# A change to a kernel

A Trainium2 kernel in Tile. Each change is traced through the code before it is run; then its result is given, and at the end why.

## The inputs

From the reference program:

~~~python
D_MODEL = 1024
BATCH = 1
SEQ = 1024
DEPTH = 1
GRID_W = 64
CTX_LEN = 256
N_MIXERS = 2
N_HY_LAYERS = (DEPTH + N_MIXERS - 1) // N_MIXERS
N_ML_LAYERS = DEPTH // N_MIXERS
EPS = 1e-6
SHORT_W = 3
HY_EMB_BANDS = 16
HY_EMB_DIM = 1 + 2 * HY_EMB_BANDS
HY_FILTER_WIDTH = 64
HY_MAX_DECAY = math.log(1e-2) / 0.3
HY_MIN_DECAY = math.log(1e-2) / 1.5
ML_INNER = 2 * D_MODEL
ML_HEADS = 4
ML_HEAD_DIM = ML_INNER // ML_HEADS
ML_QKV_BLOCK = 4
ML_N_BLOCKS = ML_INNER // ML_QKV_BLOCK
ML_CHUNK = 128
ML_NORM_EPS = 1e-5
FFN_HIDDEN = 2816
kernel_name = 'hyena_mlstm_prefix_dit'
~~~

The reference program's inputs, by name, type and shape:

~~~text
x: float32 [1, 1024, 1024]
c: float32 [1, 1024]
ctx: float32 [1, 256, 1024]
c_ctx: float32 [1024]
mod_w: float32 [1, 1024, 6144]
mod_b: float32 [1, 6144]
norm_g: float32 [1, 2, 1024]
final_g: float32 [1024]
hy_w_in: float32 [1, 1024, 3072]
hy_b_in: float32 [1, 3072]
hy_sc_w: float32 [1, 3, 3072]
hy_sc_b: float32 [1, 3072]
hy_f_w1: float32 [1, 33, 64]
hy_f_b1: float32 [1, 64]
hy_f_w2: float32 [1, 64, 64]
hy_f_b2: float32 [1, 64]
hy_f_w3: float32 [1, 64, 64]
hy_f_b3: float32 [1, 64]
hy_f_wout: float32 [1, 64, 2048]
hy_freq: float32 [1, 64]
hy_bias: float32 [1, 1024]
hy_w_out: float32 [1, 1024, 1024]
hy_b_out: float32 [1, 1024]
ml_w_in: float32 [0, 1024, 4096]
ml_conv_w: float32 [0, 3, 2048]
ml_conv_b: float32 [0, 2048]
ml_wq: float32 [0, 512, 4, 4]
ml_wk: float32 [0, 512, 4, 4]
ml_wv: float32 [0, 512, 4, 4]
ml_w_gate: float32 [0, 6144, 16]
ml_b_gate: float32 [0, 16]
ml_norm_w: float32 [0, 2048]
ml_skip: float32 [0, 2048]
ml_w_down: float32 [0, 2048, 1024]
ffn_w_up: float32 [1, 1024, 5632]
ffn_conv_w: float32 [1, 3, 3, 2816]
ffn_conv_b: float32 [1, 2816]
ffn_w_down: float32 [1, 2816, 1024]
~~~

## The kernel

This version passes the check below. Parts that the changes do not touch are left out, as marked.

~~~python
import math
from contextlib import ExitStack
import numpy as np
import concourse.bass as bass
import concourse.tile as tile
from concourse import mybir
from concourse._compat import with_exitstack
F32 = mybir.dt.float32
F32R = mybir.dt.float32r
AF = mybir.ActivationFunctionType
ALU = mybir.AluOpType
PSUM = bass.MemoryType.PSUM
DRAM = bass.MemoryType.DRAM
L = 1024
D = 1024
NF = 2048
FH = 2816
NHT = FH // 128
# ... lines 19 to 39 left out
class Kern:
    def __init__(self, ctx, tc, a):
        self.ctx, self.tc, self.nc, self.a = ctx, tc, tc.nc, a
    def pool(self, name, **kw):
        return self.ctx.enter_context(self.tc.tile_pool(name=name, **kw))
    def mm3(self, out, lh, ll, rh, rl, start, stop, **kw):
        mm = self.nc.tensor.matmul
        mm(out=out, lhsT=lh, rhs=rh, start=start, stop=False, **kw)
        mm(out=out, lhsT=lh, rhs=rl, start=False, stop=False, **kw)
        mm(out=out, lhsT=ll, rhs=rh, start=False, stop=stop, **kw)
    def split(self, hi, lo, src):
        self.nc.scalar.activation(out=hi, in_=src, func=AF.Copy)
        self.nc.vector.tensor_tensor(out=lo, in0=src, in1=hi.bitcast(F32), op=ALU.subtract)
    def bank(self, tag, name):
        pool = self.ps if tag == "mm" else self.pa
        return pool.tile([128, 512], F32, tag=tag, name=name, bufs=4)
    def run(self):
        nc, a, tc = self.nc, self.a, self.tc
        self.cp = self.pool("cp", bufs=1)
        self.wp = self.pool("wp", bufs=2)
        self.hp = self.pool("hp", bufs=1)
        self.xp = self.pool("xp", bufs=1)
        self.ps = self.pool("ps", bufs=4, space=PSUM)
        self.pas = self.ctx.enter_context(ExitStack())
        self.pa = self.pas.enter_context(self.tc.tile_pool(name="pa", bufs=4, space=PSUM))
        self.dr = self.pool("dr", bufs=1, space=DRAM)
        self.consts()
        self.wplan()
        with ExitStack() as s1:
            self.fp = s1.enter_context(tc.tile_pool(name="fp", bufs=2))
            s2 = s1.enter_context(ExitStack())
            self.sp = s2.enter_context(tc.tile_pool(name="sp", bufs=1))
            self.filter_loads()
            self.more_consts()
            self.first_loads()
            self.filter_mlp()
            self.mods_start(1, DV1)
            self.first_pre(0)
            self.mods_start(0, DV0)
            self.wsplit(1)
            self.hT, self.q = {}, {}
            with tc.high_priority():
                self.first_norm(0)
            self.wsplit(2)
            self.first_pre(1)
# ... lines 85 to 91 stand in the diff
            self.main = self.main_gen()
            self.weave(s1, s2)
            self.qsplit(0, 4, 8)
            for cp in range(2, 4):
                self.opmm(0, 0, cp)
                self.qsplit(1, 4 * cp - 8, 4 * cp - 4)
        self.fp = None
        self.op = self.pool("op", bufs=1)
        self.outproj()
        with ExitStack() as s:
            self.pas.close()
            self.pc = s.enter_context(tc.tile_pool(name="pc", bufs=2, space=PSUM))
# ... lines 104 to 106 left out
    def xtile(self, i, shape, name):
        return self.xp.tile(shape, F32, tag=f"x{i}", name=name)
    def weave(self, s1, s2):
        def switch():
            s2.close()
            self.np_ = s1.enter_context(self.tc.tile_pool(name="np", bufs=1))
# ... lines 113 to 125 left out
        for i, (name, t0, tm, t1) in enumerate(PLAN):
            n = make[name][0]
            for k in range(n):
                f = 2 * (k + 1) / n
                ev.append((t0 + (tm - t0) * f if f < 1 else tm + (t1 - tm) * (f - 1), i, k, name))
        ev.sort()
        gens, m = {}, 0
        for t, _, k, name in ev:
            while m < 26 and m < t - 1e-9:
                next(self.main)
                m += 1
            if name not in gens:
                gens[name] = make[name][1]()
            next(gens[name])
        for _ in self.main:
            pass
        for g in gens.values():
# ... lines 143 to 149 stand in the diff
        nc.scalar.activation(out=self.scl, in_=self.cvec, func=AF.Silu)
        self.mshift = {ch: cp.tile([128, KT], F32, name=f"mod{ch}") for ch in (0, 1, 3, 4)}
        self.invn = cp.tile([128, KT], F32, name="invn")
        dr = self.dr
        self.dk = dr.tile([16, 128, D], F32, name="dk")
        self.kd = dr.tile([16, 128, D], F32, name="kd")
        self.dz = [dr.tile([16, 128, 512], F32, name=f"dz{h}") for h in range(2)]
        self.dd = [dr.tile([16, 128, 512], F32, name=f"dd{h}") for h in range(2)]
        self.du = dr.tile([NHT, 128, L], F32, name="du")
        self.dx = dr.tile([8, 128, D], F32, name="dx")
        self.dg = [dr.tile([128, D], F32, name=f"dg{i}") for i in range(2)]
    def vec(self, name, shape, eng):
        t = self.cp.tile(shape, F32, name="v_" + name)
        eng.dma_start(out=t, in_=self.a[name])
        return t
    def more_consts(self):
        nc, a, cp = self.nc, self.a, self.cp
# ... lines 167 to 172 left out
        self.cw = self.vec("ffn_conv_w", [128, NHT, 9], nc.gpsimd)
        self.cb = self.vec("ffn_conv_b", [128, NHT], nc.gpsimd)
    def htile(self, k, th, hl, name, dt=F32R):
        return self.hp.tile([128, 512], dt, tag=f"h{hl}{k}_{th}", name=name)
    def ftile(self, tag, name, dt=F32, bufs=3):
        if tag in ("h", "l"):
            bufs = 4
        return self.fp.tile([128, 512], dt, tag=tag, name=name, bufs=bufs)
    def rp(self, name):
        return self.fp.tile([128, D], F32, tag="rp", name=name, bufs=4)
    def filter_loads(self):
        nc, a, sp = self.nc, self.a, self.sp
        fw = self.fp.tile([128, 512], F32, tag="az", name="fw", bufs=1)
        nc.vector.memset(fw, 0.0)
# ... lines 187 to 193 stand in the diff
            nc.scalar.dma_start(out=self.fv[64 * h:64 * h + 64], in_=a["f_vec"])
        for i, n in ((1, "hy_f_w2"), (2, "hy_f_w3")):
            for h in range(2):
                pr = slice(64 * h, 64 * h + 64)
                nc.gpsimd.dma_start(out=self.fw[i][pr, pr], in_=a[n])
    def filter_late(self):
        nc, a, sp = self.nc, self.a, self.sp
        self.woh = sp.tile([128, D], F32R, name="woh")
        self.wol = sp.tile([128, D], F32R, name="wol")
        self.split(self.woh, self.wol, self.wo)
        self.delta = sp.tile([128, D], F32, tag="delta", name="delta")
        nc.sync.dma_start(out=self.delta, in_=a["k_delta"].broadcast_to([128, D]))
        self.tneg = sp.tile([128, 16], F32, name="tneg")
# ... lines 207 to 211 left out
    def filter_mlp(self):
        nc, a, sp = self.nc, self.a, self.sp
        fv = self.fv
        self.s_h = sp.tile([128, 16, 128], F32R, name="s_h")
        self.s_l = sp.tile([128, 16, 128], F32R, name="s_l")
        zero = sp.tile([64, 1024], F32, tag="kacc", name="zero")
# ... lines 218 to 222 left out
        fb = self.cp.tile([128, 3], F32, name="fb")
        nc.vector.tensor_scalar(out=fb, in0=fv[:, 0:3], scalar1=fv[:, 3:4], scalar2=None, op0=ALU.mult)
        cur = [self.pos[hf][0:66] for hf in range(2)]
        for ly, w in enumerate(self.fw):
            for hf in range(2):
                p = self.bank("ax", f"mlp{hf}{ly}")
# ... lines 229 to 240 left out
        for hf in range(2):
            hv = cur[hf].rearrange("p (n i s) -> p n i s", n=8, i=16)
            for g in range(2):
                pr = slice(64 * g, 64 * g + 64)
                o = 64 * g + 32 * hf
                dh = self.s_h[pr, :, o:o + 32].rearrange("p i (n s) -> p n i s", n=8)
# ... lines 247 to 249 left out
    def mod_gen(self, ch, tags):
        nc, a = self.nc, self.a
        acc = self.rp(f"macc{ch}") if self.fp else self.op.tile([128, D], F32, tag="bc0", name=f"macc{ch}")
        for kt in range(KT):
# ... lines 254 to 290 left out
    def mods_start(self, ch, dv):
        nc = self.nc
        ps = [self.bank("mm", f"ms{ch}{h}") for h in range(2)]
        acc = [self.ftile("hl"[h], f"msa{ch}{h}") for h in range(2)]
# ... lines 295 to 298 left out
        for kt in range(KT):
# ... lines 300 to 312 left out
        for h in range(2):
            for j in range(4):
                js = slice(j * 128, j * 128 + 128)
                nc.tensor.matmul(out=p[:, h * 4 + j:h * 4 + j + 1], lhsT=acc[h][:, js], rhs=self.ones[:, 0:1], start=True, stop=True)
        self.mod_fin(ch, p)
    def rstd(self, ss, n, name):
        nc, cp = self.nc, self.cp
        v = cp.tile([128, n], F32, tag="rs_v", name=name + "v", bufs=2)
        nc.vector.tensor_scalar(out=v, in0=ss, scalar1=1.0 / D, scalar2=EPS, op0=ALU.mult, op1=ALU.add)
        r = cp.tile([128, n], F32, tag="rs_r", name=name + "r", bufs=2)
        nc.scalar.activation(out=r, in_=v, func=AF.Sqrt)
        nc.vector.reciprocal(out=r, in_=r)
        t = cp.tile([128, n], F32, tag="rs_t", name=name + "t", bufs=2)
        nc.vector.tensor_tensor(out=t, in0=r, in1=r, op=ALU.mult)
        nc.vector.tensor_tensor(out=t, in0=t, in1=v, op=ALU.mult)
        nc.vector.tensor_scalar(out=t, in0=t, scalar1=-0.5, scalar2=1.5, op0=ALU.mult, op1=ALU.add)
        nc.vector.tensor_tensor(out=r, in0=r, in1=t, op=ALU.mult)
        return r
    def norm_pre(self, xs, junk, name, mid=None):
        nc, cp = self.nc, self.cp
        ss = cp.tile([128, len(xs)], F32, tag="ss", name=name + "ss", bufs=2)
        for j, (x, _) in enumerate(xs):
# ... lines 335 to 338 left out
        for j, (x, xn) in enumerate(xs):
# ... lines 340 to 343 left out
    def norm_T(self, xs, g, sh, dst, tmpf, name):
        nc = self.nc
        for kt in range(KT):
# ... lines 347 to 354 left out
            hl = dst(kt)
            if hl:
                self.split(*hl, t)
    def first_loads(self):
# ... lines 359 to 365 left out
        for step in ORDER:
# ... lines 367 to 371 left out
            else:
                _, ch, k0, k1 = step
                for kt in range(k0, k1):
                    for h in range(2):
                        w = self.htile(n // 4, n % 4 // 2, "hl"[n % 2], f"mw{ch}_{kt}{h}", F32)
# ... lines 377 to 385 left out
    def first_norm(self, th):
        nc, a = self.nc, self.a
        xt = self.xin[th * 4:th * 4 + 4]
        def dst(kt):
# ... lines 390 to 405 left out
    def kern_gen(self, hf):
# ... lines 407 to 409 left out
        acc = self.kacc
        def s0(it, d):
# ... lines 412 to 417 left out
        def s1(it, d):
# ... lines 419 to 428 left out
            if i == 0:
# ... lines 430 to 435 left out
                pc = self.bank("ax", f"pc{hf}")
# ... lines 437 to 449 left out
        def s3(it, d):
            i, hf = it
            o = self.ftile("o", f"ko{i}{hf}")
            nc.scalar.activation(out=o, in_=d["p2"], func=AF.Copy)
            nc.sync.dma_start(out=self.dk[:, i * 8:i * 8 + 8, hf * 512:hf * 512 + 512], in_=o)
        yield from self.pipe(list(zip(OFF["k"], (s0, s1, s2, m2, s3))), [(i, hf) for i in range(15, -1, -1)])
# ... lines 456 to 459 left out
    def kspec_gen(self, hf):
        nc = self.nc
        cs = slice(hf * 512, hf * 512 + 512)
        pair = {}
        def ld(k2, d):
            if k2 % 2 == 0:
                pair[k2] = pair[k2 + 1] = r = self.rp(f"kr{k2}{hf}").rearrange("p (k c) -> p k c", k=2)
                nc.sync.dma_start(out=r, in_=self.dk[k2:k2 + 2, :, cs].rearrange("k p c -> p k c"))
        def lb(k2, d):
            d["bm"] = self.bmat("k_b", k2)
        def s1(k2, d):
            h = self.ftile("h", f"krh{k2}{hf}", F32R)
            l = self.ftile("l", f"krl{k2}{hf}", F32R)
            self.split(h, l, pair[k2][:, k2 % 2])
            d["hl"] = h, l
        def m1(k2, d):
            d["p"] = p = self.bank("ax", f"ks{k2}{hf}")
            self.mm3(p, *d["bm"], *d["hl"], True, True)
        def s2(k2, d):
            o = self.ftile("o", f"kso{k2}{hf}")
            nc.scalar.activation(out=o, in_=d["p"], func=AF.Copy)
            nc.sync.dma_start(out=self.kd[k2, :, cs], in_=o)
        yield from self.pipe(list(zip(OFF["s"], (ld, lb, s1, m1, s2))), range(16))
    def wplan(self):
        a = self.a
        seq = []
        for ct in range(8):
            seq += [(f"in{8 + ct}", a["hy_w_in"][8 + ct], None), (f"in{16 + ct}", a["hy_w_in"][16 + ct], None)]
# ... lines 488 to 494 stand in the diff
            name, src, cp = self.wseq[len(self.wraw)]
            raw = self.wp.tile([128, D], F32, tag="raw", name="wr" + name, bufs=2)
            nc.sync.dma_start(out=raw if cp is None else raw.rearrange("p (a b) -> p a b", a=2), in_=src)
            self.wraw.append(raw)
    def wsplit(self, n):
        nc = self.nc
        while len(self.wspl) < min(n, len(self.wseq)):
            i = len(self.wspl)
# ... lines 503 to 515 stand in the diff
                self.split(h, l, raw)
            else:
                for b in range(2):
                    bs = slice(b * 512, b * 512 + 512)
                    sc = self.invn[:, 2 * cp + b:2 * cp + b + 1]
                    nc.scalar.activation(out=h[:, bs], in_=raw[:, bs], func=AF.Copy, scale=sc)
                    nc.vector.scalar_tensor_tensor(out=l[:, bs], in0=raw[:, bs], scalar=sc, in1=h[:, bs].bitcast(F32), op0=ALU.mult, op1=ALU.subtract)
            self.wspl.append((h, l))
    def wnext(self, name):
        i = self.wi
        self.wi += 1
        assert self.wseq[i][0] == name, (self.wseq[i][0], name)
        self.wsplit(i + 1)
        self.wload(i + 3)
        self.wsplit(i + 2)
        return self.wspl[i]
    def proj(self, name, tags=("mm", "mm")):
        return self.projs([name], tags)[0]
    def projs(self, names, tags=("mm", "mm")):
        w = [self.wnext(n) for n in names]
        ps = [[self.bank(tags[h], f"{n}p{h}") for h in range(2)] for n in names]
        for h in range(2):
            for kt in range(KT):
                ks = slice(kt * 128, kt * 128 + 128)
                rh, rl = self.hT[kt, h]
                for p, (wh, wl) in zip(ps, w):
                    self.mm3(p[h], wh[:, ks], wl[:, ks], rh, rl, kt == 0, kt == KT - 1)
        return ps
    def inproj(self, ct, out, ps=None):
        nc = self.nc
        ps = ps or self.proj(f"in{ct}")
        pad = self.pads[self.npad % 2]
        self.npad += 1
        for h in range(2):
            nc.scalar.activation(out=pad[:, 1 + h * 512:513 + h * 512], in_=ps[h], func=AF.Identity, bias=self.b_in[:, ct:ct + 1])
# ... lines 551 to 555 left out
    def main_gen(self):
# ... lines 557 to 559 left out
        for ct in range(8):
            ps = self.projs([f"in{8 + ct}", f"in{16 + ct}"]) if ct == 0 else (None, None)
            x1 = self.xtile(2, [128, L], f"x1_{ct}")
# ... lines 563 to 582 left out
        for cp in range(2):
# ... lines 584 to 586 left out
    def zfft_a(self, hf):
# ... lines 588 to 590 left out
        def s0(q, d):
# ... lines 592 to 594 left out
        def s1(q, d):
# ... lines 596 to 613 left out
    def zfft_b(self, hf):
# ... lines 615 to 646 left out
        def s1(k2, d):
# ... lines 648 to 679 left out
    def gate_gen(self, hf):
# ... lines 681 to 685 left out
        def s0(ip, d):
# ... lines 687 to 689 left out
        def s1(ip, d):
# ... lines 691 to 721 left out
    def qsplit(self, th, c0, c1):
        nc, q = self.nc, self.q
        ts = slice(th * 512, th * 512 + 512)
        for ct in range(c0, c1):
# ... lines 726 to 730 left out
            self.split(h, l, x)
            q[ct, th] = (h, l)
    def opmm(self, th, dh, cp):
        if cp == 0:
            self.ops = [self.bank("mm" if dh == 0 else "ax", f"op{th}{dh}{j}") for j in range(4)]
        wh, wl = self.wnext(f"o{th}{dh}{cp}")
        for b in range(2):
            ct = 2 * cp + b
            bs = slice(b * 512, b * 512 + 512)
            qh, ql = self.q[ct, th]
            for j in range(4):
                js = slice(j * 128, j * 128 + 128)
                self.mm3(self.ops[j], qh[:, js], ql[:, js], wh[:, bs], wl[:, bs], ct == 0, ct == KT - 1)
    def outproj(self):
# ... lines 745 to 749 left out
        nc.vector.tensor_tensor(out=g1b, in0=g1b, in1=g1, op=ALU.mult)
        self.x1 = [self.xtile(t, [128, D], f"x1o_{t}") for t in range(8)]
        for th in range(2):
            x1 = self.x1[th * 4:th * 4 + 4]
            def load(j):
                t = th * 4 + j
                nc.sync.dma_start(out=x1[j], in_=a["x"][t * 128:t * 128 + 128])
                nc.vector.tensor_tensor(out=x1[j], in0=x1[j], in1=g1b, op=ALU.add)
            def evac(j, dh):
                ds = slice(dh * 512, dh * 512 + 512)
                t = op.tile([128, 512], F32, tag="ot", name=f"ot{th}{dh}{j}", bufs=2)
                nc.vector.tensor_tensor(out=t, in0=ps[j], in1=g1[:, ds], op=ALU.mult)
                nc.vector.tensor_tensor(out=x1[j][:, ds], in0=x1[j][:, ds], in1=t, op=ALU.add)
            if th:
                for cp in range(4):
                    self.opmm(th, 0, cp)
# ... lines 766 to 771 stand in the diff
                evac(cp, 0)
            ps = self.ops
            for j in range(4):
                evac(j, 1)
            for j in range(4):
                nc.sync.dma_start(out=self.dx[th * 4 + j], in_=x1[j])
            xn = [op.tile([128, D], F32, tag=f"xn{j}", name=f"xn{th}{j}") for j in range(4)]
            xs = [(x1[j], xn[j]) for j in range(4)]
            self.norm_pre(xs, lambda: op.tile([128, D], F32, tag="junk", name="junk2"), f"n2{th}")
            if th == 0:
                self.braw = [self.xtile(j, [128, 2, 512], f"braw{j}") for j in range(4)]
                self.B = {}
# ... lines 784 to 789 stand in the diff
        return self.braw[kt % 4][:, kt // 4]
    def braw1(self, name):
# ... lines 792 to 798 stand in the diff
        self.B[("11", "21")[kt // 4], kt % 4] = (h, l)
        return h, l
# ... lines 801 to 820 stand in the diff
            return
        raws = []
        for n, i in (("g", NHT + b), ("a", b)):
            r = self.wp.tile([128, D], F32, tag="raw", name=f"wru{n}{b}", bufs=2)
# ... lines 825 to 830 stand in the diff
            return
        self.up_load(b)
        g, a = self.upraw.pop(b)
        lo, hi = slice(0, 512), slice(512, 1024)
        A = {}
        def hl(which, h, l, src, eng):
            nc.scalar.activation(out=h, in_=src, func=AF.Copy)
            eng.tensor_tensor(out=l, in0=src, in1=h.bitcast(F32), op=ALU.subtract)
            for i, w in enumerate(which):
                A[w] = h[:, i * 512:i * 512 + 512], l[:, i * 512:i * 512 + 512]
# ... lines 841 to 847 stand in the diff
        tt(out=s12[:, hi], in0=s12[:, lo], in1=g[:, lo], op=ALU.subtract)
        tt(out=s43[:, hi], in0=g[:, lo], in1=a[:, lo], op=ALU.subtract)
        tt(out=s43[:, lo], in0=g[:, hi], in1=s12[:, hi], op=ALU.subtract)
        h, l = (op.tile([128, D], F32R, tag=f"xn{i}", name=f"s12{x}{b}") for i, x in enumerate("hl"))
        hl(("S1", "S2"), h, l, s12, nc.vector)
        h, l = (op.tile([128, D], F32R, tag=f"xn{2 + i}", name=f"s43{x}{b}") for i, x in enumerate("hl"))
        hl(("S4", "S3"), h, l, s43, nc.gpsimd)
# ... lines 855 to 1015 stand in the diff
def _r12(x):
    m, e = np.frexp(x)
    return np.ldexp(np.rint(m * 4096.0) / 4096.0, e)
def _hilo(x):
    hi = _r12(x)
    lo = _r12(x - hi)
    return hi.astype(np.float32), lo.astype(np.float32)
def _constants():
    p = np.arange(128)
    n2, n1s = p // 4, p % 4
    A = np.zeros((128, 128))
    for k2 in range(16):
        for s in range(8):
            m, ri = s // 2, s % 2
            ang = 2 * np.pi * ((n2 * k2) % 32) / 32
            if k2 == 0:
                col = np.ones(128) if ri == 0 else (-1.0) ** n2
            else:
                col = np.cos(ang) if ri == 0 else -np.sin(ang)
            A[:, k2 * 8 + s] = col * (n1s == m)
    Az = np.concatenate([A[0:64], A[0:64]])
    n1 = np.arange(64)
    k1 = np.arange(64)
    B = np.zeros((16, 128, 128))
    Bi = np.zeros((16, 128, 128))
    for k2 in range(1, 16):
        th = 2 * np.pi * ((n1[:, None] * (k2 + 32 * k1)[None, :]) % NF) / NF
        c, s = np.cos(th), np.sin(th)
        B[k2, 0::2, :64] = c
        B[k2, 1::2, :64] = s
        B[k2, 0::2, 64:] = -s
        B[k2, 1::2, 64:] = c
        Bi[k2, :64, 0::2] = c.T
        Bi[k2, 64:, 0::2] = -s.T
# ... lines 1050 to 1053 left out
    th = 2 * np.pi * ((n1[:, None] * k[None, :]) % NF) / NF
# ... lines 1055 to 1087 left out
    time = 4 * i[None, :] + n1s[:, None] + 64 * n2[:, None]
# ... lines 1089 to 1094 left out
    bh, bl = _hilo(B)
# ... lines 1096 to 1155 left out
~~~

## The check

Each version is built for the chip and then run in the instruction-level simulator with its race detector on. The run must end, and the outputs must be finite and agree with the reference within bounds. A version can fail by a data race, a semaphore race, a deadlock, NaN or inf, wrong values, a read of memory that it has not written, or a refusal by the build. The simulator fills memory that was never written with NaN and refuses most reads of bytes that still belong to an earlier tile. Tile gives a tile its slot at its first write; tiles of one tag take their slots in the order in which the code first writes them, while other ready work may be reordered; a deadlock over slots is found when the kernel is built.

## Change 1, to the kernel above

~~~diff
--- before.py
+++ after.py
@@ -85,7 +85,7 @@
             self.first_norm(1)
             self.filter_late()
             self.kern0 = self.kern_gen(0)
-            self.pads = [self.xtile(i, [128, L + 2], f"pad{i}") for i in range(2)]
+            self.pads = [self.xtile(i, [128, L + 32], f"pad{i}")[:, 0:L + 2] for i in range(2)]
             for p in self.pads:
                 nc.vector.memset(p[:, 0:1], 0.0)
                 nc.vector.memset(p[:, L + 1:L + 2], 0.0)
@@ -143,7 +143,7 @@
             assert next(g, None) is None
     def consts(self):
         nc, a, cp = self.nc, self.a, self.cp
-        self.ones = cp.tile([128, 128], F32, name="ones")
+        self.ones = cp.tile([128, 136], F32, name="ones")[:, 0:128]
         nc.vector.memset(self.ones, 1.0)
         self.cvec = self.vec("c", [128, KT], nc.sync)
         self.scl = cp.tile([128, KT], F32, name="scl")
@@ -187,7 +187,7 @@
         self.fw = [fw[0:66 if i == 0 else 128, 128 * i:128 * i + 128] for i in range(3)]
         pos = self.rp("pos")
         self.pos = [pos[:, h * 512:h * 512 + 512] for h in range(2)]
-        self.fv = sp.tile([128, 4], F32, name="fv")
+        self.fv = sp.tile([128, 32], F32, name="fv")[:, 0:4]
         for h in range(2):
             nc.sync.dma_start(out=self.pos[h][0:66], in_=a["k_pos"][:, h * 512:h * 512 + 512])
             nc.scalar.dma_start(out=self.fw[0][33 * h:33 * h + 33, 64 * h:64 * h + 64], in_=a["hy_f_w1"])
@@ -488,7 +488,7 @@
         seq += [(f"in{ct}", a["hy_w_in"][ct], None) for ct in range(8)]
         wo = a["hy_w_out"].rearrange("(j a p) d -> j p a d", a=2, p=128)
         seq += [(f"o{th}{dh}{cp}", wo[cp][:, :, dh * 512:dh * 512 + 512], cp) for th in range(2) for dh in range(2) for cp in range(4)]
-        self.wseq, self.wraw, self.wspl, self.wi, self.uspl = seq, [], [], 0, []
+        self.wseq, self.wraw, self.wspl, self.wi = seq, [], [], 0
     def wload(self, n):
         nc = self.nc
         while len(self.wraw) < min(n, len(self.wseq)):
@@ -503,13 +503,6 @@
             self.wload(i + 1)
             name, _, cp = self.wseq[i]
             raw = self.wraw[i]
-            if name in self.late:
-                i = self.late[name]
-                hl = tuple([self.htile(2 * i + b, 0, hl, f"w{hl}{name}{b}") for b in range(2)] for hl in "hl")
-                for b in range(2):
-                    self.split(hl[0][b], hl[1][b], raw[:, b * 512:b * 512 + 512])
-                self.wspl.append(hl)
-                continue
             h = self.wp.tile([128, D], F32R, tag="wh", name="wh" + name, bufs=2)
             l = self.wp.tile([128, D], F32R, tag="wl", name="wl" + name, bufs=2)
             if cp is None:
@@ -766,6 +759,8 @@
                     load(cp)
             ps = self.ops
             for cp in range(4):
+                if th == 1 and cp == 2:
+                    self.up_classic()
                 self.opmm(th, 1, cp)
                 if th == 0:
                     load(cp)
@@ -784,6 +779,8 @@
             else:
                 t = [op.tile([128, 2, 512], F32, tag=f"bc{j}", name=f"b12_{j}") for j in range(2)]
                 self.b12 = [t[j // 2][:, j % 2] for j in range(4)]
+                self.b22s = [op.tile([128, 512], F32, tag=("nt", "ot")[j // 2], name=f"b22_{j}", bufs=2) for j in range(4)]
+                self.tsum = {}
             self.norm_T(xs, self.mshift[4], self.mshift[3], self.b0 if th == 0 else self.b1, self.braw0 if th == 0 else self.braw1, f"n2{th}")
     def braw0(self, name):
         kt = int(name[-1])
@@ -792,7 +789,7 @@
         kt = int(name[-1])
         if kt < 4:
             return self.b12[kt]
-        self.b22 = self.op.tile([128, 512], F32, tag="nt", name=name, bufs=2)
+        self.b22 = self.b22s[kt % 4]
         return self.b22
     def b0(self, kt):
         h, l = (self.op.tile([128, 512], F32R, tag=f"h2{x}{kt}", name=f"b{x}{kt}") for x in "hl")
@@ -801,20 +798,23 @@
     def b1(self, kt):
         nc, j = self.nc, kt % 4
         r, b12 = self.braw[j], self.b12[j]
-        def put(which, out, in0, in1, k, th):
+        def keep(which, src, k, th):
+            h, l = (self.htile(k, th, x, f"t{which}{x}{j}") for x in "hl")
+            self.split(h, l, src)
+            self.B[which, j] = (h, l)
+        def sub(out, in0, in1):
             nc.vector.tensor_tensor(out=out, in0=in0, in1=in1, op=ALU.subtract)
-            h, l = (self.htile(k, th, x, f"t{which}{x}{j}") for x in "hl")
-            self.split(h, l, out)
-            self.B[f"T{which}", j] = (h, l)
         if kt < 4:
-            put(1, r[:, 0], b12, r[:, 0], j, 0)
+            keep("12", b12, 4 + j, 1)
             return None
+        b22 = self.b22
         hl = self.xp.tile([128, 2, 512], F32R, tag=f"x{kt}", name=f"b22hl{j}")
         self.B["22", j] = (hl[:, 0], hl[:, 1])
-        self.split(hl[:, 0], hl[:, 1], self.b22)
-        put(2, r[:, 0], self.b22, r[:, 0], 4 + j, 0)
-        put(3, b12, self.b22, b12, j, 1)
-        put(4, r[:, 1], r[:, 1], r[:, 0], 4 + j, 1)
+        self.split(hl[:, 0], hl[:, 1], b22)
+        self.tsum[1, j] = lambda: (sub(r[:, 0], b12, r[:, 0]), keep("T1", r[:, 0], j, 0))
+        self.tsum[2, j] = lambda: (sub(r[:, 0], b22, r[:, 0]), keep("T2", r[:, 0], j, 1))
+        self.tsum[3, j] = lambda: (sub(b12, b22, b12), keep("T3", b12, 4 + j, 1))
+        self.tsum[4, 3 - j] = lambda: (sub(r[:, 1], r[:, 1], r[:, 0]), keep("T4", r[:, 1], 4 + j, 0))
         return None
     def up_load(self, b):
         if b >= NHT:
@@ -825,6 +825,20 @@
             self.nc.sync.dma_start(out=r, in_=self.a["ffn_w_up"][i])
             raws.append(r)
         self.upraw[b] = raws
+    def up_classic(self):
+        self.upraw, self.A = {}, {}
+        self.up_load(0)
+        g, a = self.upraw.pop(0)
+        gh = self.wp.tile([128, D], F32R, tag="wh", name="gh0", bufs=2)
+        gl = self.wp.tile([128, D], F32R, tag="wl", name="gl0", bufs=2)
+        self.split(gh, gl, g)
+        A = self.A[0] = {}
+        for i in range(2):
+            s = slice(i * 512, i * 512 + 512)
+            h, l = (self.htile(4 + i, 0, x, f"ac{x}{i}") for x in "hl")
+            self.split(h, l, a[:, s])
+            A[f"A1{i + 1}"] = gh[:, s], gl[:, s]
+            A[f"A2{i + 1}"] = h, l
     def up_prep(self, b):
         nc, op = self.nc, self.op
         if b >= NHT:
@@ -841,7 +855,7 @@
         gh = self.wp.tile([128, D], F32R, tag="wh", name=f"gh{b}", bufs=2)
         gl = self.wp.tile([128, D], F32R, tag="wl", name=f"gl{b}", bufs=2)
         hl(("A11", "A12"), gh, gl, g, nc.vector)
-        s12 = self.xtile(2, [128, D], f"s12_{b}")
+        s12 = self.xtile(2, [128, D], f"s12_{b}") if b > 1 else op.tile([128, D], F32, tag="junk", name="s12_1")
         s43 = self.xtile(3, [128, D], f"s43_{b}")
         tt = nc.gpsimd.tensor_tensor
         tt(out=s12[:, lo], in0=a[:, lo], in1=a[:, hi], op=ALU.add)
@@ -855,161 +869,313 @@
         h, l = (op.tile([128, 512], F32R, tag=t, name=f"a22{x}{b}", bufs=2) for t, x in (("ot", "h"), ("nt", "l")))
         hl(("A22",), h, l, a[:, hi], nc.gpsimd)
         self.A[b] = A
-    def up_mm(self, b, out, wa, wb, start, stop):
+    def up_mm(self, b, out, wa, wb, start=False, stop=True):
         ah, al = self.A[b][wa]
         for j in range(4):
             js = slice(j * 128, j * 128 + 128)
             bh, bl = self.B[wb, j]
             self.mm3(out, ah[:, js], al[:, js], bh, bl, start and j == 0, stop and j == 3, skip_group_check=not start)
+    def up_half(self, pad, at, h):
+        nc = self.nc
+        ps = [self.bank("mm", f"uc{r}{h}") for r in range(2)]
+        for r, p in enumerate(ps):
+            for k in range(2):
+                self.up_mm(0, p, f"A{r + 1}{k + 1}", f"{k + 1}{h + 1}", k == 0)
+        nc.scalar.activation(out=pad[:, 1 + 8 * h:9 + 8 * h, 1:65], in_=ps[0].rearrange("p (r c) -> p r c", r=8), func=AF.Copy)
+        nc.scalar.activation(out=at[:, h * 512:h * 512 + 512], in_=ps[1], func=AF.Copy)
+    def up_tail(self, b, pad, at):
+        nc = self.nc
+        acc = self.pc.tile([128, L], F32, tag="acc", name=f"facc{b}", bufs=2)
+        av = acc.rearrange("p (r c) -> p r c", r=16)
+        nc.scalar.activation(out=av, in_=pad[:, 1:17, 1:65], func=AF.Identity, scale=self.cw[:, b, 4:5], bias=self.cb[:, b:b + 1])
+        for i in range(9):
+            if i == 4:
+                continue
+            dy, dx = divmod(i, 3)
+            nc.vector.scalar_tensor_tensor(out=av, in0=pad[:, dy:dy + 16, dx:dx + 64], scalar=self.cw[:, b, i:i + 1], in1=av, op0=ALU.mult, op1=ALU.add)
+        s = self.xtile(0, [128, L], f"fs{b}")
+        nc.scalar.activation(out=s, in_=acc, func=AF.Silu)
+        nc.vector.tensor_tensor(out=s, in0=at, in1=s, op=ALU.mult)
+        nc.sync.dma_start(out=self.du[b], in_=s)
+        self.A.pop(b)
     def ffn_up(self):
         nc, op = self.nc, self.op
-        pads = [op.tile([128, 18, 66], F32, name=f"fpad{i}", tag=f"fpad{i}") for i in range(2)]
-        for p in pads:
+        pads = []
+        for i in range(2):
+            p = op.tile([128, 1216], F32, name=f"fpad{i}", tag=f"fpad{i}")
             nc.gpsimd.memset(p, 0.0)
-        self.upraw, self.A = {}, {}
-        s0, tail = {}, {}
+            pads.append(p[:, 0:18 * 66].rearrange("p (r c) -> p r c", r=18))
+        s0, at, x = {}, {}, {}
         mods = self.mod_gen(5, None)
-        self.up_prep(0)
-        for b in range(NHT + 1):
+        at[0] = op.tile([128, D], F32, tag="macc", name="at0")
+        def p1(b):
+            s0[b] = self.bank("mm", f"s0_{b}")
+            self.up_mm(b, s0[b], "A11", "11", True)
+            x[b] = self.bank("mm", f"ux{b}")
+            nc.scalar.activation(out=x[b], in_=s0[b], func=AF.Copy)
+        def p2(b):
+            self.up_mm(b, x[b], "A12", "21")
+            nc.scalar.activation(out=pads[b % 2][:, 1:9, 1:65], in_=x.pop(b).rearrange("p (r c) -> p r c", r=8), func=AF.Copy)
+        def p4(b):
+            self.up_mm(b, s0[b], "A22", "T4")
+            nc.scalar.activation(out=at[b][:, 0:512], in_=s0.pop(b), func=AF.Copy)
+        self.up_half(pads[0], at[0], 0)
+        self.up_prep(1)
+        p1(1)
+        p2(1)
+        for k in sorted(self.tsum):
+            self.tsum[k]()
+        self.up_half(pads[0], at[0], 1)
+        for b in range(1, NHT + 1):
             if b < NHT:
                 self.up_prep(b + 1)
-                if b == NHT - 1:
-                    self.down_plan()
-                    self.wsplit(self.wi + 2)
-                    self.usplit(2)
-                s0[b] = self.bank("mm", f"s0_{b}")
-                self.up_mm(b, s0[b], "A11", "11", True, True)
-                x = self.bank("mm", f"ux{b}")
-                nc.scalar.activation(out=x, in_=s0[b], func=AF.Copy)
-            if b:
-                self.up_mm(b - 1, s0[b - 1], "A22", "T4", False, True)
-                tail.pop(b - 1)()
+                if b > 1:
+                    p1(b)
+            if b > 1:
+                p4(b - 1)
+            self.up_tail(b - 1, pads[(b - 1) % 2], at.pop(b - 1))
             if b == NHT:
                 break
             pad = pads[b % 2]
-            pv = pad[:, 1:17, 1:65]
             z = self.bank("mm", f"uz{b}")
             pu = op.tile([128, 2, 512], F32, tag="junk", name=f"pu{b}")
             p5, u2 = pu[:, 0], pu[:, 1]
-            at = op.tile([128, D], F32, tag="macc", name=f"at{b}") if b % 2 else self.xtile(1, [128, D], f"at{b}")
-            self.up_mm(b, z, "S1", "T1", True, True)
+            at[b] = self.xtile(1, [128, D], f"at{b}") if b % 2 else op.tile([128, D], F32, tag="macc", name=f"at{b}")
+            self.up_mm(b, z, "S1", "T1", True)
             nc.scalar.activation(out=p5, in_=z, func=AF.Copy)
-            self.up_mm(b, s0[b], "S2", "T2", False, True)
+            self.up_mm(b, s0[b], "S2", "T2")
             nc.scalar.activation(out=u2, in_=s0[b], func=AF.Copy)
-            self.up_mm(b, x, "A12", "21", False, True)
-            nc.scalar.activation(out=pad[:, 1:9, 1:65], in_=x.rearrange("p (r c) -> p r c", r=8), func=AF.Copy)
-            self.up_mm(b, z, "S4", "22", False, True)
+            if b == NHT - 1:
+                self.down_start()
+            if b > 1:
+                p2(b)
+            self.up_mm(b, z, "S4", "22")
             nc.vector.tensor_tensor(out=pad[:, 9:17, 1:65], in0=z.rearrange("p (r c) -> p r c", r=8), in1=u2.rearrange("p (r c) -> p r c", r=8), op=ALU.add)
-            self.up_mm(b, s0[b], "S3", "T3", False, True)
-            nc.vector.tensor_tensor(out=at[:, 512:1024], in0=s0[b], in1=p5, op=ALU.add)
-            def finish(b=b, pad=pad, pv=pv, at=at):
-                nc.scalar.activation(out=at[:, 0:512], in_=s0.pop(b), func=AF.Copy)
-                acc = self.pc.tile([128, L], F32, tag="acc", name=f"facc{b}", bufs=2)
-                av = acc.rearrange("p (r c) -> p r c", r=16)
-                nc.scalar.activation(out=av, in_=pv, func=AF.Identity, scale=self.cw[:, b, 4:5], bias=self.cb[:, b:b + 1])
-                for i in range(9):
-                    if i == 4:
-                        continue
-                    dy, dx = divmod(i, 3)
-                    nc.vector.scalar_tensor_tensor(out=av, in0=pad[:, dy:dy + 16, dx:dx + 64], scalar=self.cw[:, b, i:i + 1], in1=av, op0=ALU.mult, op1=ALU.add)
-                s = self.xtile(0, [128, L], f"fs{b}")
-                nc.scalar.activation(out=s, in_=acc, func=AF.Silu)
-                nc.vector.tensor_tensor(out=s, in0=at, in1=s, op=ALU.mult)
-                nc.sync.dma_start(out=self.du[b], in_=s)
-                self.A.pop(b)
-            tail[b] = finish
+            self.up_mm(b, s0[b], "S3", "T3")
+            nc.vector.tensor_tensor(out=at[b][:, 512:1024], in0=s0[b], in1=p5, op=ALU.add)
             if b >= 2:
                 next(mods, None)
-    def usplit(self, n):
+    def down_start(self):
+        NK = NHT // 2
+        P = lambda p, k0, k1: [(p, k) for k in range(k0, k1)]
+        def mix(a, b):
+            r, i = [], 0
+            for n, x in enumerate(a):
+                r.append(x)
+                while i < len(b) and i * len(a) < (n + 1) * len(b):
+                    r.append(b[i])
+                    i += 1
+            return r
+        self.dseq = (P(1, 0, 5) + mix(P(2, 0, 8), P(1, 5, NK)) + P(2, 8, NK) + P(6, 0, 2) + mix(P(5, 0, 9), P(6, 2, NK)) + P(5, 9, NK)
+                     + P(7, 0, 2) + mix(P(3, 0, NK), P(7, 2, 7)) + P(7, 7, NK) + P(4, 0, NK))
+        self.pseq = []
+        for p, k in self.dseq:
+            for x in [(5, k)] * (p == 6) + [(p, k)]:
+                if x not in self.pseq:
+                    self.pseq.append(x)
+        assert len(self.pseq) == len(self.dseq) == 7 * NK and len(set(self.dseq)) == 7 * NK
+        self.draw, self.dhl, self.cache, self.ring, self.slot = {}, {}, {}, 0, 0
+        op = self.op
+        tags = [f"h2{x}{k}" for k in range(8) for x in "hl"]
+        cache = [lambda n, t=t: op.tile([128, 512], F32, tag=t, name=n) for t in tags]
+        self.cacheb = {}
+        def wide(n, i):
+            if i % 2 == 0:
+                self.cacheb[i // 2] = op.tile([128, D], F32, tag=f"xn{i // 2}", name=n)
+            return self.cacheb[i // 2][:, i % 2 * 512:i % 2 * 512 + 512]
+        self.cachef = cache + [lambda n, i=i: wide(n, i) for i in range(6)]
+        for n in range(7):
+            self.down_load(n)
+        for n in range(4):
+            self.down_prep(n)
+    def rtile(self, name, last):
+        kinds = ("raw", "wh", "wl", "raw", "wh", "wl", "xn3") + (() if last else (4, 5, 6, 7))
+        k = kinds[self.ring % len(kinds)]
+        self.ring += 1
+        if isinstance(k, int):
+            return self.xtile(k, [128, D], name)
+        if k == "xn3":
+            return self.op.tile([128, D], F32, tag=k, name=name)
+        return self.wp.tile([128, D], F32, tag=k, name=name, bufs=2)
+    def down_load(self, n):
+        if n >= len(self.pseq):
+            return
         nc = self.nc
-        while len(self.uspl) < min(n, 2 * NHT):
-            th, kt = divmod(len(self.uspl), NHT)
-            ur = self.op.tile([128, 512], F32, tag="nt", name=f"ur{th}{kt}", bufs=2)
-            nc.sync.dma_start(out=ur, in_=self.du[kt, :, th * 512:th * 512 + 512])
-            h = self.htile(kt % 8, 1, "h", f"uh{th}{kt}")
-            l = self.htile(kt % 8, 1, "l", f"ul{th}{kt}")
-            self.split(h, l, ur)
-            self.uspl.append((h, l))
-    def down_plan(self):
-        a = self.a
-        LAST = 4
-        for i in range(2 * LAST):
-            self.late[f"d{i // LAST}{NHT - LAST + i % LAST}"] = i % LAST
-        self.wseq += [(f"d{th}{kt}", a["ffn_w_down"][kt * 128:kt * 128 + 128], None) for th in range(2) for kt in range(NHT)]
+        p, k = self.pseq[n]
+        K = k + NHT // 2
+        w, u = self.a["ffn_w_down"], self.du
+        lo, hi = slice(0, 512), slice(512, 1024)
+        def ld(t, sl, src):
+            nc.sync.dma_start(out=t[:, sl], in_=src)
+        def wr(kk, sl):
+            return w[kk * 128:kk * 128 + 128, sl]
+        full = slice(0, 1024)
+        plan = {
+            1: [[(lo, u[k][:, lo]), (hi, wr(k, lo))]],
+            2: [[(lo, u[K][:, lo]), (hi, wr(K, lo))]],
+            5: [[(full, u[k])], [(full, wr(k, full))], [(lo, u[K][:, hi]), (hi, wr(K, hi))]],
+            6: [],
+            7: [[(full, u[k])], [(lo, wr(k, hi)), (hi, wr(K, hi))]],
+            3: [[(lo, u[K][:, lo]), (hi, wr(K, hi))]],
+            4: [[(lo, u[K][:, hi]), (hi, wr(K, lo))]],
+        }[p]
+        r = []
+        for i, parts in enumerate(plan):
+            t = self.rtile(f"dr{p}_{k}_{i}", p == 4)
+            for sl, src in parts:
+                ld(t, sl, src)
+            r.append((t[:, lo], t[:, hi]))
+        self.draw[p, k] = r
+    def down_prep(self, n):
+        if n >= len(self.pseq):
+            return
+        nc = self.nc
+        p, k = self.pseq[n]
+        r = self.draw.pop((p, k))
+        vt, gt = nc.vector.tensor_tensor, nc.gpsimd.tensor_tensor
+        if p in (1, 2):
+            a, b = r[0]
+        elif p == 5:
+            (a11, a21), (b11, b12), (a22, b22) = r
+            gt(out=a21, in0=a21, in1=a22, op=ALU.add)
+            gt(out=b12, in0=b12, in1=b11, op=ALU.subtract)
+            a, b = a21, b12
+            ca, cb = (self.cachef[2 * k + i](f"c{i}_{k}") for i in range(2))
+            self.cache[k] = ca, cb
+        elif p == 6:
+            a, b = self.cache[k]
+        elif p == 7:
+            (a11, a21), (b12, b22) = r
+            gt(out=a11, in0=a11, in1=a21, op=ALU.subtract)
+            gt(out=b22, in0=b22, in1=b12, op=ALU.subtract)
+            a, b = a11, b22
+        elif p == 3:
+            a, b = r[0]
+            vt(out=a, in0=a, in1=self.cache[k][0], op=ALU.subtract)
+        else:
+            a, b = r[0]
+            gt(out=b, in0=b, in1=self.cache[k][1], op=ALU.subtract)
+        hl = []
+        for src in (a, b):
+            i = self.slot % 16
+            self.slot += 1
+            g, i = divmod(i, 4)
+            kt, th = ((i, 0), (i, 1), (4 + i, 1), (4 + i, 0))[g]
+            h, l = (self.htile(kt, th, x, f"d{x}{p}_{k}_{len(hl)}") for x in "hl")
+            self.split(h, l, src)
+            hl.append((h, l))
+        if p == 5:
+            vt(out=ca, in0=a, in1=a11, op=ALU.subtract)
+            vt(out=cb, in0=b22, in1=b, op=ALU.subtract)
+        self.dhl[p, k] = hl
+    def down_mm(self, n, js=range(4)):
+        p, k = self.dseq[n]
+        (ah, al), (bh, bl) = self.dhl[p, k]
+        bank = self.bA if p in (1, 6, 7, 4) else self.bB
+        first = p in (1, 2, 5) and k == 0
+        for j in js:
+            c = slice(j * 128, j * 128 + 128)
+            self.mm3(bank[j], ah[:, c], al[:, c], bh, bl, first, k == NHT // 2 - 1, skip_group_check=p not in (1, 2, 5))
     def ffn_down(self):
         nc, a, op = self.nc, self.a, self.op
+        vt, gt = nc.vector.tensor_tensor, nc.gpsimd.tensor_tensor
         g2 = self.g2
-        self.x1 = [self.xtile(t, [128, D], f"x1r_{t}") for t in range(8)]
+        lo, hi = slice(0, 512), slice(512, 1024)
+        NK = NHT // 2
+        self.bA = [self.bank("mm", f"dA{j}") for j in range(4)]
+        self.bB = [self.bank("ax", f"dB{j}") for j in range(4)]
+        self.x1, self.ssf = {}, {}
+        def resid(t):
+            self.x1[t] = self.xtile(t, [128, D], f"x1r_{t}")
+            nc.sync.dma_start(out=self.x1[t], in_=self.dx[t])
+        def four(tags, name):
+            r = []
+            for t in tags:
+                w = op.tile([128, 1216 if t[0] == "f" else D], F32, tag=t, name=name + t)
+                r += [w[:, lo], w[:, hi]]
+            return r
         fg = op.tile([128, D], F32, tag="bc1", name="fg")
         nc.sync.dma_start(out=fg, in_=a["final_g"].broadcast_to([128, D]))
+        N = len(self.dseq)
         LAST = 4
-        for th in range(2):
-            ps = [[self.bank("mm" if dh == 0 else "ax", f"dn{th}{j}{dh}") for dh in range(2)] for j in range(4)]
-            def mms(j, kts, dhs=(0, 1)):
-                js = slice(j * 128, j * 128 + 128)
-                for dh in dhs:
-                    for kt, uh, ul, wh, wl in kts:
-                        self.mm3(ps[j][dh], uh[:, js], ul[:, js], wh[dh], wl[dh], kt == 0, kt == NHT - 1)
-            group = []
-            for kt in range(NHT):
-                if 10 <= kt < 14:
-                    t = th * 4 + kt - 10
-                    nc.sync.dma_start(out=self.x1[t], in_=self.dx[t])
-                wh, wl = self.wnext(f"d{th}{kt}")
-                if not isinstance(wh, list):
-                    wh, wl = ([w[:, dh * 512:dh * 512 + 512] for dh in range(2)] for w in (wh, wl))
-                self.usplit(th * NHT + kt + 3)
-                uh, ul = self.uspl[th * NHT + kt]
-                group.append((kt, uh, ul, wh, wl))
-                if (th and kt == 0) or kt >= NHT - LAST:
-                    continue
-                if kt == 0:
-                    for dh in (1, 0):
-                        for j in range(4):
-                            mms(j, group, (dh,))
-                else:
-                    for j in range(4):
-                        mms(j, group)
-                group = []
-            if th == 0:
-                self.wsplit(self.wi + 2)
-            for j in range(4):
-                mms(j, group)
-                self.finish(th, j, ps[j], g2, fg)
-    late = {}
-    def finish(self, th, j, ps, g2, fg):
-        nc, op = self.nc, self.op
-        n = f"{th}{j}"
-        t = th * 4 + j
-        y = op.tile([128, D], F32, tag=f"xn{j % 2}", name="y" + n)
-        ss = op.tile([128, 2], F32, tag="ss2", name="ssf" + n, bufs=2)
-        jk = op.tile([128, D], F32, tag="junk", name="jk" + n)
-        halves = [slice(0, 512), slice(512, 1024)]
-        last = th == 1 and j >= 2
-        yf = y
-        if last and j == 3:
-            yf = op.tile([128, D], F32, tag="macc", name="yf")
-        for dh, ds in enumerate(halves):
-            nc.vector.tensor_tensor(out=y[:, ds], in0=ps[dh], in1=g2[:, ds], op=ALU.mult)
-            nc.vector.tensor_tensor(out=y[:, ds], in0=y[:, ds], in1=self.x1[t][:, ds], op=ALU.add)
-            nc.scalar.activation(out=jk[:, ds], in_=y[:, ds], func=AF.Square, accum_out=ss[:, dh:dh + 1])
-            if last:
-                nc.vector.tensor_tensor(out=yf[:, ds], in0=y[:, ds], in1=fg[:, ds], op=ALU.mult)
-        s1 = op.tile([128, 1], F32, tag="ss1", name="sst" + n, bufs=2)
-        nc.vector.tensor_tensor(out=s1, in0=ss[:, 0:1], in1=ss[:, 1:2], op=ALU.add)
-        r = self.rstd(s1, 1, "rf" + n)
-        o = op.tile([128, D], F32, tag=f"xn{2 + j % 2}", name="of" + n)
-        dst = self.a["out"][t * 128:t * 128 + 128]
-        if last:
-            for dh, ds in enumerate(halves):
-                if j == 3 and dh == 0:
-                    nc.vector.tensor_scalar(out=o[:, ds], in0=yf[:, ds], scalar1=r, scalar2=None, op0=ALU.mult)
-                else:
-                    nc.scalar.activation(out=o[:, ds], in_=yf[:, ds], func=AF.Copy, scale=r)
-                nc.sync.dma_start(out=dst[:, ds], in_=o[:, ds])
-        else:
-            nc.vector.scalar_tensor_tensor(out=o, in0=y, scalar=r, in1=fg, op0=ALU.mult, op1=ALU.mult)
-            nc.sync.dma_start(out=dst, in_=o)
+        for n in range(N - LAST):
+            self.down_load(n + 7)
+            self.down_prep(n + 4)
+            p, k = self.dseq[n]
+            if (p, k) == (1, 4):
+                for t in range(4):
+                    resid(t)
+            if (p, k) == (7, NK - 2):
+                for t in range(4, 8):
+                    resid(t)
+            self.down_mm(n)
+            if k < NK - 1:
+                continue
+            if p == 1:
+                p1 = four(("fpad0", "fpad1"), "p1")
+                for j in range(4):
+                    nc.scalar.activation(out=p1[j], in_=self.bA[j], func=AF.Copy)
+            elif p == 2:
+                for j in range(4):
+                    vt(out=p1[j], in0=self.bB[j], in1=p1[j], op=ALU.add)
+                    gt(out=p1[j], in0=p1[j], in1=g2[:, lo], op=ALU.mult)
+                    gt(out=self.x1[j][:, lo], in0=self.x1[j][:, lo], in1=p1[j], op=ALU.add)
+            elif p == 6:
+                u2 = four(("junk", "macc"), "u2")
+                for j in range(4):
+                    nc.scalar.activation(out=u2[j], in_=self.bA[j], func=AF.Copy)
+            elif p == 5:
+                p5 = four(("fpad0", "fpad1"), "p5")
+                for j in range(4):
+                    nc.scalar.activation(out=p5[j], in_=self.bB[j], func=AF.Copy)
+            elif p == 7:
+                for j in range(4):
+                    vt(out=p5[j], in0=self.bA[j], in1=p5[j], op=ALU.add)
+                self.yf = []
+                for j in range(4):
+                    y = self.x1[4 + j][:, hi]
+                    gt(out=p5[j], in0=p5[j], in1=g2[:, hi], op=ALU.mult)
+                    gt(out=y, in0=y, in1=p5[j], op=ALU.add)
+                    self.sq(4 + j, 1, y, p5[j])
+                    gt(out=y, in0=y, in1=fg[:, hi], op=ALU.mult)
+            elif p == 3:
+                for j in range(4):
+                    vt(out=u2[j], in0=self.bB[j], in1=u2[j], op=ALU.add)
+                for j in range(4):
+                    y = self.x1[j]
+                    vt(out=u2[j], in0=u2[j], in1=g2[:, hi], op=ALU.mult)
+                    vt(out=y[:, hi], in0=y[:, hi], in1=u2[j], op=ALU.add)
+                    self.sq(j, 0, y[:, lo], u2[j])
+                    self.sq(j, 1, y[:, hi], u2[j])
+                    r = self.rfin(j)
+                    nc.vector.scalar_tensor_tensor(out=y, in0=y, scalar=r, in1=fg, op0=ALU.mult, op1=ALU.mult)
+                    nc.sync.dma_start(out=a["out"][j * 128:j * 128 + 128], in_=y)
+        for j in range(4):
+            for n in range(N - LAST, N):
+                self.down_mm(n, [j])
+            t = 4 + j
+            y = self.x1[t]
+            o = op.tile([128, 512], F32, tag="ot", name=f"dt{j}", bufs=2)
+            jk = op.tile([128, 512], F32, tag="nt", name=f"dj{j}", bufs=2)
+            vt(out=o, in0=self.bA[j], in1=g2[:, lo], op=ALU.mult)
+            vt(out=y[:, lo], in0=y[:, lo], in1=o, op=ALU.add)
+            self.sq(t, 0, y[:, lo], jk)
+            vt(out=y[:, lo], in0=y[:, lo], in1=fg[:, lo], op=ALU.mult)
+            r = self.rfin(t)
+            dst = a["out"][t * 128:t * 128 + 128]
+            nc.scalar.activation(out=y[:, hi], in_=y[:, hi], func=AF.Copy, scale=r)
+            nc.sync.dma_start(out=dst[:, hi], in_=y[:, hi])
+            nc.vector.tensor_scalar(out=y[:, lo], in0=y[:, lo], scalar1=r, scalar2=None, op0=ALU.mult)
+            nc.sync.dma_start(out=dst[:, lo], in_=y[:, lo])
+    def sq(self, t, h, y, junk):
+        if t not in self.ssf:
+            self.ssf[t] = self.op.tile([128, 2], F32, tag=f"ss2{t}", name=f"ssf{t}")
+        self.nc.scalar.activation(out=junk, in_=y, func=AF.Square, accum_out=self.ssf[t][:, h:h + 1])
+    def rfin(self, t):
+        ss = self.ssf[t]
+        s1 = self.op.tile([128, 1], F32, tag="ss1", name=f"sst{t}", bufs=2)
+        self.nc.vector.tensor_tensor(out=s1, in0=ss[:, 0:1], in1=ss[:, 1:2], op=ALU.add)
+        return self.rstd(s1, 1, f"rf{t}")
 @with_exitstack
 def hyena_ffn_kernel(ctx: ExitStack, tc: tile.TileContext, a):
     Kern(ctx, tc, a).run()
~~~

### Trace

1. The diff, hunk by hunk.
- Pads, `ones`, `fv` become wider tiles with a sliced view (tags x0/x1, cp, sp).
- `wplan` drops `uspl`; `wsplit` drops the `late` branch.
- `outproj`: `up_classic()` at th=1, cp=2.
- `b22s`: four tiles on nt/ot (two each); `tsum` is new.
- `b1`: keeps B12 on htile (4+j,1) and defers T1–T4 to lambdas.
- `up_classic`: block 0 on raw, wh, wl, htile (4,0),(5,0).
- `up_prep`: s12 of b=1 moves to tag junk.
- `ffn_up`: `up_half`, `up_tail`, `p1/p2/p4`, banks mm, pads of 1216 columns.
- `down_start` to `ffn_down`: seven-product scheme, 77 steps, banks mm (bA) and ax (bB), rings on raw/wh/wl/xn3/x4–7, caches on h2* and xn0–2.

2. Widened tiles. `ones` is memset through its 128-column view. `fv` is written and read in columns 0:4 only. The x0/x1 pads use L+2 of L+32. `fpad` is memset whole, then viewed 18*66=1188 of 1216. Nothing reads the tail. Growth is a few hundred bytes; the full total cannot be formed.

3. `up_classic`. Is there a slot cycle with the last output weights? `wnext("o111")` has split o112 and loaded raw o113. Code order on raw: o113, g0, a0; on wh: o111, o112, gh0, o113. g0 takes o112's raw; gh0 takes o111's wh after `opmm(1,1,1)`. o113's wh takes o112's slot after `opmm(1,1,2)`, and a0 takes raw o113 after that split. `opmm(1,1,2)` needs none of these. No cycle. The htile used by `qsplit` is left out; th=0 data is finished by then on its apparent indexing.

4. `up_half` for block 0. g gives A11,A12 and a gives A21,A22; `f"{k + 1}{h + 1}"` gives B11,B21 for h=0 and B12,B22 for h=1. ps[0] goes to pad rows 1:9 or 9:17, ps[1] to `at` halves. "12" is written by `keep("12", b12, 4 + j, 1)`, "22" by the split in `b1`. Both exist as keys before use.

5. `tsum` runs in code before `up_half(...,1)`, and T3 takes htile (4+j,1) from B12, while T4 of j=0,1 takes (4,0),(5,0) from A21/A22. Is the old data overwritten? A tile's slot is released only after all its accessors, the later-written matmuls included, so T3 and T4 wait. Does `up_half(1)` wait on T3 or T4? It needs A, "12", "22" and two mm banks, which are freed by ACT copies of uc00 and uc10. None depends on T3/T4, so it closes.

6. `up_prep(1)` precedes `tsum` too, and takes x3 for s43 (braw3 still there) and ot/nt for A22 (the four `b22` tiles). s43 needs T4 of j=3, which is first in key order via `3 - j`; it takes htile (7,0), chained to T2 and T1 only. A22 needs a T3 subtraction, which runs in place on b12 and needs no htile slot. S4, S3 and A22 are read by later matmuls; p1(1) and p2(1) use only gh1/gl1. The gh1 slot is o113's. Ready work may pass the waiting instructions, so no cycle.

7. Algebra of the lambdas in sorted order: r0=B12−B11 (T1), r0=B22−T1 (T2), b12=B22−B12 (T3), r1=B21−T2 (T4). Each in-place value is last needed by the next line. Lambdas capture locals per call, so j does not leak.

8. mm banks in `ffn_up`. Live at worst: s0[b-1], s0[b], ux, and uz[b-1] until it is read; uz[b] follows p4(b-1). Four fit. `x[b]` is seeded by ACT and then accumulated with start=False. The Trainium skill's PSUM page says ACT writes leave `has_written` alone, and a matmul adds only where it is set. ux1 is the fourth bank after uc00, uc10, s0_1. `opmm` writes all 512 columns of each mm bank; whether `norm_T` uses mm banks later is left out. Steady blocks find banks fully written by s0, ux, uz groups. The matmuls of `mod_gen` are also left out; their place at the end of an iteration, before the next s0 and ux, is unchanged.

9. Pads: p2(b) writes `pads[b % 2]`, last read by `up_tail(b-2)`, which is earlier. `at`: block 0 macc, odd x1, even macc; tail(b-1) pops before reuse. At b=22, p4(21) and tail(21) run, then break. A[0] exists for the pop.

10. `down_start` at b=21, after S1·T1 and S2·T2. Four preps write htiles (0..3,0) and (0..3,1): T1 and T2, whose last reads are already written. Loads 0..6 use raw,wh,wl,raw,wh,wl,xn3. The first wh takes gh20's slot; the second waits for p2(21), and xn3 waits for S3(21), both later in code. Do those matmuls need loads 4..6? No; only `down_prep(4)` in `ffn_down` and later reads them. Closed.

11. Sequence sizes. Counts: 11 each for seven products =77; `mix` appends all of b at its last trip. pseq[22+2k]=(5,k), pseq[23+2k]=(6,k). In dseq (6,0)=22, (6,1)=23, (5,k)=24+2k for k≤8, (6,k)=21+2k for k≥2, (5,9)=42, (5,10)=43. Prepared up to n+4: (6,k) at n=21+2k needs 23+2k, present.

12. Operand ring: 8 entries. Entry m is replaced by prep m+8, at trip m+4, ahead of that trip's matmul. So a matmul at m+3 or before is written ahead of that prep. (5,k): m=22+2k, used at m+2. (5,10): m=42, used 43. (6,k) is used no later than its own m. Elsewhere m equals n. It closes.

13. Raw ring: 11 tiles. At a load the previous three entries plus the new are outstanding; worst is four p=7 entries, 8 tiles. The p=4 switch: 22+33+22+11=88 tiles; the last six before it are kinds 5..10 (wl, xn3, x4–x7). Ring 88 mod 7=4 gives wh, free; 89 gives wl with a second slot; 90 gives xn3 at trip 61, while its old entry 63 was prepared at trip 59. `resid(4..7)` comes at (7,9)=64, after prep 65 at trip 61 finished x4–7. Clean.

14. Caches: 16 h2 tags and six half tiles =22=2·11. First write is at prep of (5,0), trip 18, after p2(21) ended "11"/"21" reads. `wide` makes xn tiles on even i; the order k=8,9,10 keeps that. No cache is reused.

15. Products: bA=P1, then +P6, +P7, +P4; bB=P2, then P5 restarted, +P3. C11=P1+P2. u2=P1+P6 is copied at 41, before P7 at 44. C22=bA+p5. C12=bB+u2 with bB=P5+P3. C21 adds A22·(B21−T2). p=3 uses A12−S2 against B22. Signs agree. Restarting bB at 24 follows evacuation at p=2's end, 21. Accumulating products find bits set by full 512-column writes.

16. Residuals: x0–3 load at (1,4), used at p=2. For t=4..7, the high square is taken before the fg multiply, the low square at the end, and `rfin` follows both. GpSimd operands are SBUF only (p1, p5, x1, g2, fg); each DVE instruction has at most one PSUM input. p=3 ends by 61 and junk/macc are not retaken. The last four preps are done by trip 72. Closed.

17. Weighing. No fault appears in the printed lines. The riskiest access is T3 taking B12's slots before `up_half(0..., 1)` is written in code; it is closed by the release after all accessors and by `up_half` needing nothing from T3. Residual doubt lies in left-out bank use and space. The forecast is a pass.

Verdict before the run: it passes the check (chance of passing: 80 in 100).

### Result

The version passed the check. It also gave the right result on a Trainium2 chip.

## Why change 1 passed

A near version deadlocked:

~~~text
DeadlockException: Deadlock detected!
Tile dr4_6_0_11132 (needed by I-11133, InstDMACopy from kernel.py::1009) is waiting for a slot of tag 'x4' of pool 'xp' (bufs=1); all of that tag's slots are held by x1r_4_11088.
Tile dr4_7_0_11180 (needed by I-11181, InstDMACopy from kernel.py::1009) is waiting for a slot of tag 'x5' of pool 'xp' (bufs=1); all of that tag's slots are held by x1r_5_11090.
Tile dr4_8_0_11204 (needed by I-11205, InstDMACopy from kernel.py::1009) is waiting for a slot of tag 'x6' of pool 'xp' (bufs=1); all of that tag's slots are held by x1r_6_11092.
[cut]
~~~

From that version to this one:

~~~diff
--- before.py
+++ after.py
@@ -989,6 +989,6 @@
         for n in range(4):
             self.down_prep(n)
-    def rtile(self, name):
-        kinds = ("raw", "wh", "wl", "raw", "wh", "wl", 4, 5, 6, 7, "xn3")
+    def rtile(self, name, last):
+        kinds = ("raw", "wh", "wl", "raw", "wh", "wl", "xn3") + (() if last else (4, 5, 6, 7))
         k = kinds[self.ring % len(kinds)]
         self.ring += 1
@@ -1022,5 +1022,5 @@
         r = []
         for i, parts in enumerate(plan):
-            t = self.rtile(f"dr{p}_{k}_{i}")
+            t = self.rtile(f"dr{p}_{k}_{i}", p == 4)
             for sl, src in parts:
                 ld(t, sl, src)
@@ -1073,8 +1073,8 @@
         (ah, al), (bh, bl) = self.dhl[p, k]
         bank = self.bA if p in (1, 6, 7, 4) else self.bB
-        first = p in (1, 2) and k == 0
+        first = p in (1, 2, 5) and k == 0
         for j in js:
             c = slice(j * 128, j * 128 + 128)
-            self.mm3(bank[j], ah[:, c], al[:, c], bh, bl, first, k == NHT // 2 - 1, skip_group_check=not first)
+            self.mm3(bank[j], ah[:, c], al[:, c], bh, bl, first, k == NHT // 2 - 1, skip_group_check=p not in (1, 2, 5))
     def ffn_down(self):
         nc, a, op = self.nc, self.a, self.op
@@ -1085,5 +1085,5 @@
         self.bA = [self.bank("mm", f"dA{j}") for j in range(4)]
         self.bB = [self.bank("ax", f"dB{j}") for j in range(4)]
-        self.x1 = {}
+        self.x1, self.ssf = {}, {}
         def resid(t):
             self.x1[t] = self.xtile(t, [128, D], f"x1r_{t}")
@@ -1106,5 +1106,5 @@
                 for t in range(4):
                     resid(t)
-            if (p, k) == (7, NK - 3):
+            if (p, k) == (7, NK - 2):
                 for t in range(4, 8):
                     resid(t)
@@ -1168,5 +1168,4 @@
             nc.vector.tensor_scalar(out=y[:, lo], in0=y[:, lo], scalar1=r, scalar2=None, op0=ALU.mult)
             nc.sync.dma_start(out=dst[:, lo], in_=y[:, lo])
-    ssf = {}
     def sq(self, t, h, y, junk):
         if t not in self.ssf:
~~~

The tightest place is the raw-operand ring when product 4 begins. `resid(t)` for t=4..7 gives tags x4 to x7 to `x1r_4`..`x1r_7`. Each is read until the closing loop, whose `vt(out=o, in0=self.bA[j], ...)` needs every product-4 matmul into that bank. A product-4 operand that needs one of those slots therefore waits on a tile that waits on that operand.

The near version's `kinds` always held 4, 5, 6, 7. With 88 tiles before product 4, (4,6) is ring tile 94. In that list 94 mod 11 = 6 is x4, the message's `dr4_6_0` held off by `x1r_4`; `dr4_7_0` and `dr4_8_0` follow on x5 and x6.

Here `(() if last else (4, 5, 6, 7))` with `p == 4` keeps product 4 on raw, wh, wl and xn3. The last x4 to x7 operands are entries 64 and 65, prepared by trip 61, before `resid` at trip 64. Moving `resid` from `NK - 3` (trip 63) to `NK - 2` is not the cure by count: the load of (4,6) falls at trip 65, after both; that change alone is not run.

The deciding rule is the message's: with bufs=1, a held slot blocks the next tile of its tag. The pass in the simulator and the right result on the chip are both reported.

The trace in hindsight. The forecast was right. Step 13 decided it: it counts 88 tiles, places the last x4–x7 operands before `resid` and moves product 4 to the seven-kind ring. It does not say that an x4 operand after `resid` would close a cycle, and step 17 names T3 and B12 as the riskiest access instead. One clause of step 7 is false: the T2 value in r0 is last needed by the T4 subtraction, two lines on, not by the next line; no line overwrites r0 in between, so the verdict stands. Steps 3 and 8 leaned on left-out lines (`qsplit`, `norm_T`, `mod_gen`). The pass and the chip result settle those doubts and the untotalled space for this version.

To carry over. When a rotating operand ring shares single-buffer tags with tiles that live until the end, count the ring to its last entries and check that none needs such a slot after the long-lived tile has taken it, if that tile's last reader depends on the operand.
